# Hybrid layer with GLA, S5 and RG-LRU mixers and gated MLP

A Trainium2 kernel in Tile, and a series of changes to it. Each change is traced through the code, then its result is given.

The kernel normalises 1024 rows of 1024 columns, runs three mixers and an output projection, and then a gated convolutional MLP whose up and down projections each use seven block products. Matmul operands are split into a high F32R part and a low remainder, and three matmuls per operand pair accumulate into PSUM banks of 512 columns. In `down`, `psteps` lists the steps (product, group, row tile); Vector adds finished sums into the row tiles `X[0]` to `X[7]`, and the generators in `later` normalise each tile and store it. Almost all large SBUF tiles share the 48 slots of `slots`, and `d_loads` paces loads by counting live tiles, while `d_ops` paces operand splits by planned time. The instruction order of the engines is fixed by the order of the code under `manual_schedule`, and tracked reads and writes of each tile supply the waits between engines.

## The inputs

The reference program's inputs, by name, type and shape:

~~~text
x: float32 [1, 1024, 1024]
attn_norm: float32 [1, 1024]
w_in: float32 [1, 1024, 2320]
gla_w_gk_up: float32 [1, 16, 256]
gla_b_gk: float32 [1, 256]
gla_norm: float32 [1, 128]
s5_lambda_re: float32 [1, 16, 64]
s5_lambda_im: float32 [1, 16, 64]
s5_log_dt: float32 [1, 16]
s5_b_re: float32 [1, 16, 64, 16]
s5_b_im: float32 [1, 16, 64, 16]
s5_c_re: float32 [1, 16, 16, 64]
s5_c_im: float32 [1, 16, 16, 64]
s5_d: float32 [1, 256]
s5_w_glu: float32 [1, 256, 256]
s5_b_glu: float32 [1, 256]
s5_norm: float32 [1, 256]
rg_conv_w: float32 [1, 4, 256]
rg_conv_b: float32 [1, 256]
rg_w_a: float32 [1, 4, 64, 64]
rg_b_a: float32 [1, 256]
rg_w_x: float32 [1, 4, 64, 64]
rg_b_x: float32 [1, 256]
rg_lambda: float32 [1, 256]
rg_norm: float32 [1, 256]
w_out: float32 [1, 1024, 1024]
mlp_norm: float32 [1, 1024]
w_up: float32 [1, 1024, 5632]
mlp_conv_w: float32 [1, 3, 2816]
mlp_conv_b: float32 [1, 2816]
w_down: float32 [1, 2816, 1024]
final_norm: float32 [1024]
~~~

## The kernel

This version passes the check below. Parts that the changes do not touch are left out, as marked.

~~~python
import heapq
import math
from contextlib import ExitStack
import concourse.bass as bass
import concourse.tile as tile
from concourse import mybir
from concourse.masks import make_identity
from concourse._compat import with_exitstack
F32 = mybir.dt.float32
F32R = mybir.dt.float32r
I32 = mybir.dt.int32
AF = mybir.ActivationFunctionType
ALU = mybir.AluOpType
PSUM = bass.MemoryType.PSUM
MUL, ADD, SUB, MAX, MIN = ALU.mult, ALU.add, ALU.subtract, ALU.max, ALU.min
P = 128
D = 1024
T = 1024
NK = D // P
DFF = 2816
NF = DFF // P
EPS = 1e-6
Q0, K0, V0, G0, GK0, S0, RX0, RG0 = 0, 256, 512, 1024, 1536, 1552, 1808, 2064
MAGIC = 12582912.0
NSLOT = 48
GFF = 2
NSC = 4
TBL = 0.4
XLAG = 2
XN = 0.65
LAT = 1.0
GLAD = 1.5
GLAD2 = 2.0
POLL = 0.3
PRE = 8
DS0 = 12
LEAD = 7.0
GT = 3
TPRE = 120.0
DCAP = 48
# ... lines 41 to 43 left out
CV = 1
XE = 2
PD = 0.0
OPR = ("mg", "mggg", "mgsg", "ms")
ORDER = [('s', 0), ('s', 1), ('q', 0), ('k', 0), ('gk', 0), ('v', 0), ('g', 0), ('g', 1), ('v', 1), ('q', 1), ('k', 1), ('rx', 0), ('rx', 1), ('g', 3), ('g', 2), ('rg', 0), ('rg', 1)]
DLY = {
# ... lines 50 to 88 left out
):
    nc = tc.nc
    G = nc.gpsimd
# ... lines 92 to 102 left out
    xin = x[0]
    yout = out[0]
    def f32(ap):
        return ap.bitcast(F32)
    const = ctx.enter_context(tc.tile_pool(name="const", bufs=1))
    slots = ctx.enter_context(tc.tile_pool(name="slots", bufs=NSLOT))
    dram = ctx.enter_context(tc.tile_pool(name="dram", bufs=1, space=bass.MemoryType.DRAM))
    psA = ctx.enter_context(tc.tile_pool(name="psA", bufs=2, space=PSUM))
    scr_u = dram.tile([256, 8, P], F32, tag="scr_u", name="scr_u")
    scr_k = dram.tile([2, 8, 16, 8, P], F32, tag="scr_k", name="scr_k")
    scr_x = dram.tile([8, P, D], F32, tag="scr_x", name="scr_x")
    scr_a = dram.tile([NF, P, T], F32, tag="scr_a", name="scr_a")
    scr_t = dram.tile([4, 11, P, 512], F32, tag="scr_t", name="scr_t")
    scr_y = dram.tile([2, P, 8, P], F32, tag="scr_y", name="scr_y")
    def fxt(shape, name, dt=F32, bufs=1):
        return const.tile(list(shape), dt, tag=name, name=name, bufs=bufs)
    ct = fxt
    def st(shape=(P, 1024), name="st", dt=F32):
        return slots.tile(list(shape), dt, tag="s", name=name)
    class Carve:
        def __init__(self, name):
            self.t, self.o, self.n = None, 1024, name
        def __call__(self, shape, dt=F32):
# ... lines 126 to 132 left out
            if dt is not F32:
                ap = ap.bitcast(dt)
            if len(shape) > 2:
                ax = " ".join("abcde"[i] for i in range(len(shape) - 1))
                ap = ap.rearrange(f"p ({ax}) -> p {ax}", **{"abcde"[i]: shape[i + 1] for i in range(len(shape) - 1)})
            return ap
    ET = mybir.EngineType
# ... lines 140 to 143 left out
        def __init__(self, eng, key, fix, per):
            self.e, self.k, self.f, self.p = eng, key, fix, per
        def __getattr__(self, name):
            fn = getattr(self.e, name)
            def call(*a, **k):
                if name != "dma_start":
                    n = 1
                    for d in a[0].shape[1:]:
                        n *= d
                    c = self.f + n * self.p
                    busy[self.k] = max(busy[self.k], clk[0]) + c
                    tnow[0] = max(tnow[0] + c, busy[self.k]) + 0.15
                return fn(*a, **k)
            return call
    V = Eng(nc.vector, "V", 0.07, 1.04e-3)
    A = Eng(nc.scalar, "A", 0.2, 0.84e-3)
    def mm(ps, lhsT, rhs, start=True, stop=True):
        n = 1
        for d in rhs.shape[1:]:
            n *= d
        clk[0] += max(n, 256) / 2400.0 if rhs.dtype == F32R else max(n * 4, 512) / 2400.0
        nc.tensor.matmul(ps, lhsT, rhs, start=start, stop=stop)
    def tp(ps, src, idn=None):
        clk[0] += 0.11
        nc.tensor.transpose(ps, src, ident if idn is None else idn)
    heap, seq = [], [0]
    def push(t, task):
        heapq.heappush(heap, (t, seq[0], task))
        seq[0] += 1
    def spawn(gen, delay, name):
        push(clk[0] + DLY.get((name, 0), delay), [gen, name, 0])
    def run(filler):
        while True:
            if heap and heap[0][0] <= clk[0]:
                _, _, task = heapq.heappop(heap)
                tnow[0] = clk[0]
                mark(task)
                d = next(task[0], None)
                if d is None:
                    continue
                if d < 0:
                    push(clk[0] + (POLL, TBL, XN)[-1 - d], task)
                else:
                    task[2] += 1
                    d = max(d, tnow[0] - clk[0] + LAT)
                    push(clk[0] + DLY.get((task[1], task[2]), d), task)
            elif filler is not None and (mark(None), next(filler, None))[1]:
                pass
            elif heap:
# ... lines 193 to 195 left out
    def pm(name="pm"):
        return psA.tile([P, 512], F32, tag="mm", name=name, bufs=2)
    def sm(name="sm"):
        return psA.tile([P, 512], F32, tag="sm", name=name, bufs=2)
    def gm(name="gm"):
        return psA.tile([P, 512], F32, tag="gm", name=name, bufs=4)
    HS = [slice(0, 512), slice(512, 1024)]
    def load(ap):
        raw = st(name="raw")
        nc.sync.dma_start(raw.rearrange("p (k c) -> p k c", c=ap.shape[2]) if len(ap.shape) == 3 else raw, ap)
        return raw
    def split_raw(raw):
        hi, lo = st(name="whi", dt=F32R), st(name="wlo", dt=F32R)
        A.copy(hi, raw)
        V.tensor_tensor(lo, raw, f32(hi), op=SUB)
        return hi, lo
    def cols(src, c0, n=P, r0=0, r1=D):
        return src[r0:r1, c0:c0 + n].rearrange("(k p) c -> p k c", p=P)
    def by_k(hl):
        return tuple(a.rearrange("p (k c) -> p k c", c=P) for a in hl)
    def split_cols(src, c0):
        return by_k(split_raw(load(cols(src, c0))))
    def split_rows(src, k):
        return split_raw(load(src[k * P:(k + 1) * P, :]))
    wq, GL = {}, {}
    wraw = {}
    BASE = {"s": S0, "rx": RX0, "rg": RG0, "q": Q0, "k": K0, "g": G0}
    def fetch_raw(key):
        if key in wraw:
            return
        kind, i = key
        if kind == "v":
            wraw[key] = [load(cols(w_in, V0 + i * 256, 256, kk * 512, kk * 512 + 512)) for kk in range(2)]
        elif kind == "gk":
            cvg = GL["cv"] = Carve("gkw")
            raw = cvg([P, NK, 16])
            nc.sync.dma_start(raw, cols(w_in, GK0, 16))
            wraw[key] = raw
        else:
            wraw[key] = load(cols(w_in, BASE[kind] + i * P))
    def fetch(key):
        if key in wq:
            return
        fetch_raw(key)
        raw = wraw[key]
        if key[0] == "v":
            wq[key] = [split_raw(r) for r in raw]
        elif key[0] == "gk":
            gh = ct([P, NK, 32], "gh", F32R)
            A.copy(gh[:, :, 0:16], raw)
            V.tensor_tensor(gh[:, :, 16:32], raw, f32(gh[:, :, 0:16]), op=SUB)
            wq[key] = gh
        else:
            wq[key] = by_k(split_raw(raw))
    order = list(ORDER)
    ident = ct([P, P], "ident")
    make_identity(nc, ident)
    ones = ct([P, P], "ones")
    V.memset(ones, 1.0)
    mhalf = ct([P, 32], "mhalf")
    V.memset(mhalf, -0.5)
    with tc.manual_schedule(engines={mybir.EngineType.SP}):
        xts = []
        cv0 = Carve("rows")
        R1, R2, R0, R3 = cv0([P, P]), cv0([P, P]), cv0([P, P]), cv0([P, P])
        for R in (R0, R3, R1, R2):
            V.memset(R, 0.0)
        def rows(t, r, src, n, w=P):
            nc.sync.dma_start(t[r:r + n, 0:w], src)
        ldt = cv0([P, 2])
        cv = Carve("s5p")
        nats = [cv([P, 2, 64]) for _ in range(4)]
        br, bi = cv([P, 8, 16]), cv([P, 8, 16])
        def s5_rows():
            nc.sync.dma_start(ldt[32:40, :], s5_log_dt.rearrange("(a b) -> a b", b=2))
            rows(R3, 0, s5_lambda_re.rearrange("(a b) p -> a (b p)", b=2), 8)
            rows(R3, 8, s5_lambda_im.rearrange("(a b) p -> a (b p)", b=2), 8)
            rows(R3, 16, rg_lambda.rearrange("(k p) -> k p", p=P), 2)
        for tt in range(8):
            xts.append(st(name="xt"))
            nc.sync.dma_start(xts[tt], xin[tt * P:(tt + 1) * P, :])
            if tt == 0:
                rows(R0, 0, attn_norm.rearrange("(k p) -> k p", p=P), 8)
            if tt in (3, 5):
                fetch_raw(order[(tt - 3) // 2])
            if tt == 3:
                s5_rows()
        for i, s_d in enumerate((s5_c_re, s5_c_im)):
            for g8 in range(2):
                nc.sync.dma_start(nats[i * 2 + g8][:, 0, :], s_d[g8 * 8:(g8 + 1) * 8].rearrange("g h p -> (g h) p"))
        for t_, s_d in ((br, s5_b_re), (bi, s5_b_im)):
            nc.sync.dma_start(t_, s_d.rearrange("(a b) p h -> (b p) a h", b=2))
        fetch_raw(order[2])
        fetch_raw(order[3])
        rows(R1, 8, mlp_norm.rearrange("(k p) -> k p", p=P), 8)
        rows(R1, 16, gla_b_gk.rearrange("(k p) -> k p", p=P), 2)
        rows(R1, 18, gla_norm.rearrange("(k p) -> k p", p=P), 1)
        rows(R1, 19, s5_b_glu.rearrange("(k p) -> k p", p=P), 2)
        rows(R1, 21, s5_norm.rearrange("(k p) -> k p", p=P), 2)
        rows(R1, 23, rg_conv_w.rearrange("w (k p) -> (w k) p", p=P), 8)
        rows(R1, 31, rg_conv_b.rearrange("(k p) -> k p", p=P), 2)
        rows(R1, 33, rg_b_a.rearrange("(k p) -> k p", p=P), 2)
        rows(R1, 35, rg_b_x.rearrange("(k p) -> k p", p=P), 2)
        rows(R1, 37, rg_norm.rearrange("(k p) -> k p", p=P), 2)
        rows(R2, 0, mlp_conv_w.rearrange("w (k p) -> (w k) p", p=P), 66)
        rows(R2, 66, mlp_conv_b.rearrange("(k p) -> k p", p=P), 22)
        rows(R2, 88, s5_d.rearrange("(k p) -> k p", p=P), 2)
    pc3 = ct([P, 40], "pc3")
    pc1 = ct([P, P], "pc1")
    pc2 = ct([P, P], "pc2")
    c_an = ct([P, 8], "c_an")
    hhi = [st(name=f"hhi{k}", dt=F32R) for k in range(NK)]
    hlo = [st(name=f"hlo{k}", dt=F32R) for k in range(NK)]
    def stat_op(src, junk, n):
        ss = fxt([P, 1], "ss1", bufs=8)
        A.activation(junk, src, AF.Square, accum_out=ss)
        V.tensor_scalar(ss, ss, 1.0 / n, EPS, MUL, ADD)
        G.tensor_tensor(ss, ss, mhalf[:, 0:1], op=ALU.pow)
        return ss
    def norm_T(src_tiles, gain, h_, l_, k):
        n = len(src_tiles) * P
        ps = gm("pT")
        for j, s in enumerate(src_tiles):
            tp(ps[:, j * P:(j + 1) * P], s[:, k * P:(k + 1) * P])
        A.activation(h_, ps[:, :n], AF.Copy, scale=gain[:, k:k + 1])
        V.scalar_tensor_tensor(l_, ps[:, :n], gain[:, k:k + 1], f32(h_), MUL, SUB)
    done = set()
    def x_stats(hf):
        for tt in range(hf * 4, hf * 4 + 4):
            xt = xts[tt]
            ss = stat_op(xt, st(name="junk"), D)
            V.tensor_scalar(xt, xt, ss, None, MUL)
    def x_norm(hf):
        for k in range(NK):
            norm_T(xts[hf * 4:hf * 4 + 4], c_an, hhi[k][:, HS[hf]], hlo[k][:, HS[hf]], k)
            if k >= XLAG:
                done.add(("h", hf, k - XLAG))
            yield -3
        for k in range(NK - XLAG, NK):
            done.add(("h", hf, k))
            yield -3
# ... lines 337 to 352 left out
    c_d = pc2[:, 88:90]
    hv = ct([P, 16], "hv")
    spc = ct([P, 4], "spc")
    DT = {}
    def n8(w=8):
        return cv([P, w])
    def vts(a, s1, s2, o0, o1=None, o=None, w=8):
        o = n8(w) if o is None else o
        if o1 is None:
            V.tensor_scalar(o, a, s1, None, o0)
        else:
            V.tensor_scalar(o, a, s1, s2, o0, o1)
        return o
    def vtt(a, b, op, o=None, w=8):
        o = n8(w) if o is None else o
        V.tensor_tensor(o, a, b, op=op)
        return o
    def vst(a, s, b, o0, o1, o=None, w=8):
        o = n8(w) if o is None else o
        V.scalar_tensor_tensor(o, a, s, b, o0, o1)
        return o
# ... lines 374 to 386 left out
    def exp_full(a, w=8):
        p, s = exp_parts(a, w)
        return vst(p, 1.0, s, ADD, MUL, w=w)
    sp2, sp4 = spc[:, 0:2], spc[:, 2:4]
    def params_s5():
        V.tensor_copy(R3[32:40, :].rearrange("a (b p) -> a b p", b=2),
                      ldt[32:40, :].unsqueeze(2).to_broadcast([8, 2, 64]))
        ps = sm("psR")
        tp(ps[:, 0:40], R3[0:40, :], ident[0:40, 0:40])
        V.tensor_copy(pc3, ps[:, 0:40])
# ... lines 397 to 417 left out
    def c_transpose():
        for i, t_ in enumerate((Cr, Ci)):
            for g8 in range(2):
                nat = nats[i * 2 + g8]
                ps = sm("psC")
                tp(ps[:, :P], nat.rearrange("a b p -> a (b p)"))
                pv = ps[:, :P].rearrange("q (a b h) -> q a b h", b=2, h=16)
                A.mul(t_[0:64, g8 * 4:(g8 + 1) * 4, :], pv[0:64, :, 0, :], 1.0 - 2.0 * i)
                A.mul(t_[64:128, g8 * 4:(g8 + 1) * 4, :], pv[64:128, :, 1, :], 1.0 - 2.0 * i)
        done.add("C")
        return
        yield
    def params():
        for R, pc in ((R1, pc1), (R2, pc2)):
            ps = sm("psR")
            tp(ps[:, :P], R)
            V.tensor_copy(pc, ps[:, :P])
# ... lines 435 to 443 left out
    def s5_tables():
# ... lines 445 to 461 left out
        A.activation(sn, th, AF.Sin)
        A.activation(shf, th, AF.Sin, scale=0.5)
        s2 = vtt(shf, shf, MUL)
        yield -2
# ... lines 466 to 492 left out
        def cmul(o_re, o_im, a_re, a_im, b_re, b_im, tmps, eng=V):
            u1, u2 = tmps
            eng.tensor_tensor(u1, a_im, b_im, op=MUL)
            eng.tensor_tensor(u2, a_re, b_im, op=MUL)
            eng.tensor_tensor(o_re, a_re, b_re, op=MUL)
            eng.tensor_tensor(o_im, a_im, b_re, op=MUL)
            eng.tensor_tensor(o_re, o_re, u1, op=SUB)
            eng.tensor_tensor(o_im, o_im, u2, op=ADD)
        pt = [cv([P, 8, 4]) for i in range(4)]
        yield -2
        def bc(ap, n):
            return ap.unsqueeze(2).to_broadcast([P, 8, n])
# ... lines 505 to 514 left out
        for i in range(3):
# ... lines 516 to 518 left out
            ui = vts(ab, 2.0, None, MUL, o=ab)
        rho = ct([P, 8], "rho")
        vtt(ea, ea, MUL, o=rho)
        rho = vtt(rho, rho, MUL, o=rho)
# ... lines 523 to 555 left out
        def bj(ap):
            return ap.unsqueeze(2).to_broadcast(sh4)
        yield -2
        def bh(ap):
            return ap.unsqueeze(3).to_broadcast(sh4)
        Er, Ei = st(sh4, "Er"), st(sh4, "Ei")
# ... lines 562 to 564 left out
        V.tensor_copy(pf, pw[:, :, :, 0:8])
        V.tensor_tensor(o3, bj(Ci), bh(pf[:, 1]), op=MUL)
        V.tensor_tensor(Er, bj(Cr), bh(pf[:, 0]), op=MUL)
        yield -2
        V.tensor_tensor(Er, Er, o3, op=ADD)
        V.tensor_tensor(o4, bj(Cr), bh(pf[:, 1]), op=MUL)
        V.tensor_tensor(Ei, bj(Ci), bh(pf[:, 0]), op=MUL)
        V.tensor_tensor(Ei, Ei, o4, op=SUB)
        yield -2
# ... lines 574 to 588 left out
        G.memset(Kp[:, :, 0:112], 0.0)
        ps = sm("psK")
        for q2 in range(2):
            for im, (B_, E_) in enumerate(((Bdr, Er), (Bdi, Ei))):
                for i in range(4):
                    gp = q2 * 4 + i
# ... lines 595 to 602 left out
        for q2 in range(2):
            k0 = Kp[:, q2, 112:240]
            win = bass.AP(k0.tensor, k0.offset, [list(k0.ap[0]), [-16, 8], [1, P]])
            nc.sync.dma_start(scr_k[q2].rearrange("g h j n -> (g h) j n"), win)
            Mt.append(st((P, 8, P), f"Mt{q2}"))
            nc.sync.dma_start(Mt[q2], scr_k[q2].rearrange("g h j n -> (h j) g n"))
# ... lines 609 to 714 left out
    gsc = {}
    def group_scale(name, ys, scale, keys):
        while any(key not in done for key in keys):
            yield -1
# ... lines 719 to 735 left out
    def rg_weights():
        cv2 = Carve("smw")
        rgw = cv2([P, 2, 2, P])
        rgs["wg"] = wg = cv2([P, 2, 256])
        G.memset(rgw, 0.0)
        for gi, wsrc in enumerate((rg_w_a, rg_w_x)):
            for h2 in range(2):
                hs = slice(h2 * 64, (h2 + 1) * 64)
                nc.sync.dma_start(rgw[hs, :, gi, hs], wsrc.rearrange("(c h) i j -> h i c j", h=2)[h2])
        nc.sync.dma_start(wg, s5_w_glu.rearrange("(k p) c -> p k c", p=P))
        rgs["w"] = rgw
# ... lines 747 to 776 left out
    def s5_half(q):
# ... lines 778 to 802 left out
        S_ = st((P, 2, 4, P), "Sq")
# ... lines 804 to 984 left out
    def gla_norm(po, o2):
        ssg = fxt([P, 4], "ssg", bufs=4)
        junk = fxt([P, P], "sqo", bufs=2)
        for j in range(4):
            A.activation(junk, po[j // 2][:, j % 2 * P:(j % 2 + 1) * P], AF.Square, accum_out=ssg[:, j:j + 1])
        V.tensor_scalar(ssg, ssg, 1.0 / P, EPS, MUL, ADD)
        G.tensor_tensor(ssg, ssg, mhalf[:, 0:4], op=ALU.pow)
        for j in range(4):
            A.activation(o2[:, j % 2, j // 2, :], po[j // 2][:, j % 2 * P:(j % 2 + 1) * P], AF.Copy, scale=ssg[:, j:j + 1])
    def gla_out(p, hf, og):
        while any(("g", p * 2 + h2) not in done for h2 in range(2)):
            yield -1
        ot = osb[p, hf] = st((P, 2, 512), f"ot{p}{hf}")
        for h2 in range(2):
            ps = gm("pog")
            for b in range(4):
                tp(ps[:, b * P:(b + 1) * P], og[:, b, h2, :])
            V.tensor_tensor(ot[:, h2, :], ps, GL["sg", p * 2 + h2][:, HS[hf]], op=MUL)
            yield 0.5
        done.add(("o", p, hf))
    yh, yl, wo, X = {}, {}, {}, []
    def split(src, gain, hi, lo):
        A.activation(hi, src, AF.Copy, scale=gain)
        V.scalar_tensor_tensor(lo, src, gain, f32(hi), MUL, SUB)
    def split_y(k, srcs, gn):
        yh[k], yl[k] = st(name=f"yh{k}", dt=F32R), st(name=f"yl{k}", dt=F32R)
        n = T // len(srcs)
        for i, src in enumerate(srcs):
            split(src, gn, yh[k][:, i * n:(i + 1) * n], yl[k][:, i * n:(i + 1) * n])
# ... lines 1014 to 1037 left out
    PH = [(4, ["s5y", order[-2]]), (0, [("o", 0, 0), ("o", 0, 1)]), (6, [("rgy", 0), ("rgy", 1)]),
          (2, [("o", 1, 0), ("o", 1, 1)])]
    GS = {4: "s", 6: "r"}
# ... lines 1041 to 1075 left out
    def h2_pair(key):
        if key not in hb_:
            hb_[key] = ([st((P, 2, 512), "h2hi", F32R) for _ in range(2)], [st((P, 2, 512), "h2lo", F32R) for _ in range(2)])
        return hb_[key]
    def h2_raw(key):
        if key not in hraw:
            hraw[key] = [st((P, 2, 512), "hraw") for _ in range(2)]
        return hraw[key]
    def h2_split(key, i, raw=None):
        raw = hraw[key][i] if raw is None else raw
        hi, lo = hb_.setdefault(key, ([], []))
        hi.append(st((P, 2, 512), "h2hi", F32R))
        lo.append(st((P, 2, 512), "h2lo", F32R))
        A.copy(hi[i], raw)
        V.tensor_tensor(lo[i], raw, f32(hi[i]), op=SUB)
    def h2_norm(hf):
        for k in range(NK):
            ps = gm("pT")
            for j, s in enumerate(xns[hf * 4:hf * 4 + 4]):
                tp(ps[:, j * P:(j + 1) * P], s[:, k * P:(k + 1) * P])
            key = ("B11", "B21", "B12", "B22")[hf * 2 + k // 4]
# ... lines 1097 to 1099 left out
            if key == "B12":
                A.activation(raw, ps, AF.Copy, scale=g_)
                if k == 0:
                    done.add("h2x")
# ... lines 1104 to 1106 left out
            elif key == "B22":
                if H2A[k - 4]:
                    A.activation(raw, ps, AF.Copy, scale=g_)
                else:
                    V.tensor_scalar(raw, ps, g_, None, MUL)
            else:
                hi, lo = h2_pair(key)
                A.activation(hi[i][:, j, :], ps, AF.Copy, scale=g_)
                A.activation(raw, ps, AF.Copy, scale=g_)
                V.scalar_tensor_tensor(lo[i][:, j, :], ps, g_, f32(hi[i][:, j, :]), MUL, SUB)
            if k % 4 == 3:
# ... lines 1118 to 1133 left out
    def pd():
        pdn[0] += 1
        return (pm, gm, sm, gm)[pdn[0] % 4]("pd")
    def half(t_, i):
        return t_[:, HS[i]]
    UR, UW, UB = {}, {}, {}
    def up_fetch(f):
        if f < NF and f not in UR:
            UR[f] = [st(name="wu"), st(name="wg")]
            for t_, c0 in zip(UR[f], (f * P, DFF + f * P)):
                nc.sync.dma_start(t_.rearrange("p (k c) -> p k c", c=P), cols(w_up, c0))
    def up_steps(f):
        if f >= NF or f in UW:
# ... lines 1147 to 1178 left out
    def up_prep(f):
        for _ in up_steps(f):
            pass
    def up_mm(f, i, ps):
        hi, lo, key = UW[f][i]
        bh, bl = hb_[key]
        for k in range(4):
            wh, wl = hi[:, k * P:(k + 1) * P], lo[:, k * P:(k + 1) * P]
            xh, xl = bh[k // 2][:, k % 2, :], bl[k // 2][:, k % 2, :]
            mm(ps, wh, xh, k == 0, False)
            mm(ps, wh, xl, False, False)
            mm(ps, wl, xh, False, k == 3)
            yield True
    def conv(f, hf):
        ub, ac = UB[f]["ub"], UB[f]["ac"]
        sl, o0 = HS[hf], hf * 512
        A.activation(ac[:, sl], ub[:, 2 + o0:514 + o0], AF.Identity, bias=m_cb[:, f:f + 1], scale=m_cw[:, 44 + f:45 + f])
        V.scalar_tensor_tensor(ac[:, sl], ub[:, 1 + o0:513 + o0], m_cw[:, 22 + f:23 + f], ac[:, sl], MUL, ADD)
        V.scalar_tensor_tensor(ac[:, sl], ub[:, o0:512 + o0], m_cw[:, f:f + 1], ac[:, sl], MUL, ADD)
        A.activation(ac[:, sl], ac[:, sl], AF.Gelu_apprx_tanh)
    def up_step(f, i):
        if f < 0:
            return
        B = UB.setdefault(f, {})
        ps = pd()
        if i == 1:
            B["ub"] = fxt([P, 3 + T], "xb", bufs=2)
            V.memset(B["ub"][:, 0:2], 0.0)
            B["ac"], B["u"], B["u4"] = st(name="ac"), st(name="u2"), st(name="u4")
        yield from up_mm(f, i, ps)
        m1, u2, u4, c22 = half(B["u"], 0), half(B["u"], 1), half(B["u4"], 0), half(B["u4"], 1)
        if i == 1:
# ... lines 1211 to 1224 left out
        elif i == 3:
            V.tensor_tensor(B["ub"][:, 514:1026], u4, ps, op=ADD)
            if f < 2 and CV:
                conv(f, 0)
            conv(f, 1)
# ... lines 1230 to 1233 left out
        else:
            V.tensor_tensor(u2, u2, ps, op=ADD)
            V.tensor_tensor(half(B["ac"], 0), half(B["ac"], 0), u2, op=MUL)
            nc.sync.dma_start(scr_a[f], B["ac"])
            del UB[f], UW[f]
    def up():
        for i, key in ((1, "B11"), (2, "B21"), (5, "B12"), (6, "B22"), (3, "B22"), (7, "B22"), (4, "B22")):
            while key not in done:
                yield False
            if i == 5:
                up_fetch(2)
            if i == 3:
                up_prep(2)
                up_fetch(3)
            for f in (0, 1):
                yield from up_step(f, i)
        for f in range(2, NF):
            for n_, i in enumerate((1, 2, 6, 5, 3, 7, 4)):
                if i == 6:
                    up_prep(f + 1)
                    up_fetch(f + 2)
                if f == NF - 1 and n_ > 1:
                    d_loads(DS0 + 4 * (n_ - 2))
                    d_ops(LEAD - 3.0 * (6 - n_))
                yield from up_step(f, i)
    GRP = [(0, 1)] + [(g, 2) for g in range(1, 11, 2)]
    S2s = {}
    def dload(src, n):
        t_ = st((P, n, 512), "rr")
        nc.sync.dma_start(t_, src)
        return t_
    def lda(i, j, g):
        f0, n = GRP[g]
        return dload(scr_a[j * 11 + f0:j * 11 + f0 + n, :, HS[i]].rearrange("f p t -> p f t"), n)
    def ldb(j, l, g):
        f0, n = GRP[g]
        r0 = (j * 11 + f0) * P
        return dload(w_down[r0:r0 + n * P, HS[l]].rearrange("(f p) c -> p f c", p=P), n)
    def ldw(i, g):
        f0, n = GRP[g]
        return dload(scr_t[i - 1, f0:f0 + n].rearrange("f p c -> p f c"), n)
    def comb(a, b, op, o=None):
        o = st(tuple(a.shape), "cmb") if o is None else o
        V.tensor_tensor(o, a, b, op=op)
        return o
    def split_hi(raw):
        hi = st(tuple(raw.shape), "dhi", F32R)
        A.copy(hi, raw)
        return raw, hi
    def split_lo(rh):
        raw, hi = rh
        lo = st(tuple(raw.shape), "dlo", F32R)
        V.tensor_tensor(lo, raw, f32(hi), op=SUB)
        return hi, lo
    DR, DO, dU, dU4 = {}, {}, [], []
    def d_load(pr, g):
        if pr == 1:
# ... lines 1291 to 1301 left out
    def d_comp(pr, g):
        raw = DR.pop((pr, g))
        if pr == 6:
# ... lines 1305 to 1312 left out
            yield
            DO[6, g] = split_lo(s2) + t2
            yield
            t1 = split_lo(t1)
            yield
            DO[5, g] = split_lo(s1) + t1
            return
        b_ = split_hi(raw[-1])
        if pr in (1, 2, 4):
            a_ = split_hi(raw[0])
        else:
            a_ = comb(raw[0], raw[1] if pr == 7 else S2s.pop(g), SUB, raw[0])
            yield
            a_ = split_hi(a_)
        b_ = split_lo(b_)
        yield
        DO[pr, g] = split_lo(a_) + b_
    def t_pre():
        for g in range(len(GRP)):
            f0, n = GRP[g]
            b12, b11, b22, b21 = (ldb(j, l, g) for j, l in ((0, 1), (0, 0), (1, 1), (1, 0)))
            yield 9.0
            comb(b12, b11, SUB, b11)
            t3 = comb(b22, b12, SUB, b12)
            t2 = comb(b22, b11, SUB, b22)
            t4 = comb(b21, t2, SUB, b21)
            yield 10.0
            for i, t_ in enumerate((b11, t2, t3, t4)):
                nc.sync.dma_start(scr_t[i, f0:f0 + n].rearrange("f p c -> p f c"), t_)
    def d_mm(pr, g, tt, ps, first, last):
        ah, al, bh, bl = DO[pr, g]
        n = GRP[g][1]
        sl = slice(tt * P, (tt + 1) * P)
        for i in range(n):
            mm(ps, ah[:, i, sl], bh[:, i, :], first and i == 0, False)
            mm(ps, ah[:, i, sl], bl[:, i, :], False, False)
            mm(ps, al[:, i, sl], bh[:, i, :], False, last and i == n - 1)
            yield True
    part = {}
    def finish_half(tt):
        part[tt] = fxt([P, 1], "ssp", bufs=4)
        A.activation(st((P, 512), "junk"), X[tt][:, HS[1]], AF.Square, accum_out=part[tt])
        V.tensor_scalar(part[tt], part[tt], 1.0 / D, EPS, MUL, ADD)
    def finish(tt, fnb):
        xo = st(name="xo")
        if tt in part:
            ss = fxt([P, 1], "ss1", bufs=8)
            A.activation(xo[:, HS[0]], X[tt][:, HS[0]], AF.Square, accum_out=ss)
            V.tensor_scalar(ss, ss, 1.0 / D, part[tt], MUL, ADD)
            G.tensor_tensor(ss, ss, mhalf[:, 0:1], op=ALU.pow)
            for h_ in HS:
                V.scalar_tensor_tensor(xo[:, h_], X[tt][:, h_], ss, fnb[:, h_], MUL, MUL)
                nc.sync.dma_start(yout[tt * P:(tt + 1) * P, h_], xo[:, h_])
            return
        ss = stat_op(X[tt], xo, D)
        V.scalar_tensor_tensor(xo, X[tt], ss, fnb, MUL, MUL)
        nc.sync.dma_start(yout[tt * P:(tt + 1) * P, :], xo)
    NG = len(GRP)
    seq_ = [(1, g) for g in range(NG)] + [(2, g) for g in range(NG)]
    seq_ += [(6, 0)]
    for g_ in range(1, NG):
        seq_ += [(6, g_), (5, g_ - 1)]
    seq_ += [(5, NG - 1)] + [(pr, g) for pr in (7, 3, 4) for g in range(NG)]
    psteps = [(pr, g, tt) for pr, g in seq_ if pr != 4 or g < GT for tt in range(4)]
    psteps += [(4, g, tt) for tt in range(4) for g in range(GT, NG)]
    items = [x_ for x_ in seq_ if x_[0] != 5]
    RAW = {1: 2, 2: 2, 6: 5, 7: 3, 3: 2, 4: 2}
    OUT = {1: 4, 2: 4, 6: 9, 7: 4, 3: 4, 4: 4}
    NOP = {1: 2, 2: 2, 6: 6, 7: 3, 3: 3, 4: 2}
    t_use, t_ = {}, 0.0
    for pr, g, tt in psteps:
        t_use.setdefault((pr, g), t_)
        t_ += GRP[g][1] * 0.65
    dst = dict(ld=0, live=0, resv=0)
    ops = []
    for it in items:
        w = 0.07 + GRP[it[1]][1] * 0.533
        ops += [(t_use[it] - (NOP[it[0]] - j) * w, it, j) for j in range(NOP[it[0]])]
    gens = {}
    def d_loads(cap):
        while dst["ld"] < len(items):
            pr, g = items[dst["ld"]]
            if dst["live"] + dst["resv"] + RAW[pr] + OUT[pr] > cap:
                return
            d_load(pr, g)
            dst["live"] += RAW[pr]
            dst["resv"] += OUT[pr]
            dst["ld"] += 1
    def d_ops(t):
        while ops and ops[0][0] <= t and ops[0][1] in items[:dst["ld"]]:
            _, it, j = ops.pop(0)
            if j == 0:
                gens[it] = d_comp(*it)
                dst["live"] += OUT[it[0]]
                dst["resv"] -= OUT[it[0]]
            next(gens[it], None)
            if j == NOP[it[0]] - 1:
                next(gens[it], None)
                dst["live"] -= RAW[it[0]] + (1 if it[0] == 3 else 0)
    def down():
        fnb = st(name="fnb")
        nc.sync.dma_start(fnb, final_norm.unsqueeze(0).to_broadcast([P, D]))
        acc = {}
        later = []
        dst["live"] += 1
        def add(tt, cf, ps):
            xs_ = X[tt][:, HS[cf]]
            V.tensor_tensor(xs_, xs_, ps, op=ADD)
        def loadx(h_):
            dst["live"] += 4
            for tt in range(h_ * 4, h_ * 4 + 4):
                X[tt] = st(name=f"X{tt}")
                nc.sync.dma_start(X[tt], scr_x[tt])
        def finish(tt):
            xo = st(name="xo")
            ss = fxt([P, 1], "ss1", bufs=8)
            if tt < 4:
                A.activation(xo, X[tt], AF.Square, accum_out=ss)
            else:
                A.activation(xo[:, HS[0]], X[tt][:, HS[0]], AF.Square, accum_out=ss)
            yield
            V.tensor_scalar(ss, ss, 1.0 / D, EPS if tt < 4 else part[tt], MUL, ADD)
            G.tensor_tensor(ss, ss, mhalf[:, 0:1], op=ALU.pow)
            yield
            for h_ in HS if tt == 7 else [slice(0, D)]:
                V.scalar_tensor_tensor(xo[:, h_], X[tt][:, h_], ss, fnb[:, h_], MUL, MUL)
                nc.sync.dma_start(yout[tt * P:(tt + 1) * P, h_], xo[:, h_])
            dst["live"] -= 1
        def finish_half(tt):
            part[tt] = fxt([P, 1], "ssp", bufs=4)
            A.activation(st((P, 512), "junk"), X[tt][:, HS[1]], AF.Square, accum_out=part[tt])
            yield
            V.tensor_scalar(part[tt], part[tt], 1.0 / D, EPS, MUL, ADD)
        part, t = {}, 0.0
        with tc.manual_schedule(engines={ET.Activation, ET.DVE, ET.Pool}):
            for n_, (pr, g, tt) in enumerate(psteps):
                d_ops(t + LEAD)
                d_loads(DCAP)
                d_ops(t + LEAD)
                first, last = g == 0, g == NG - 1
                if tt == 0 and first:
                    if pr in (1, 6, 7, 4):
                        acc["X"] = [gm("dX") for _ in range(4)]
                    else:
                        acc["Y"] = [pm("dY"), pm("dY"), sm("dY"), sm("dY")]
                ps = acc["Y" if pr in (2, 5, 3) else "X"][tt]
                yield from d_mm(pr, g, tt, ps, first, last)
                t += GRP[g][1] * 0.65
                if (pr, g, tt) in ((1, 2, 0), (6, 3, 0)):
                    loadx(0 if pr == 1 else 1)
                if last:
                    if pr == 1:
                        if tt == 0:
                            dU.extend(st((P, 2, 512), "dU") for _ in range(2))
                            dst["live"] += 2
                    u = dU[tt // 2][:, tt % 2, :]
                    if pr == 1:
                        A.copy(u, ps)
                        add(tt, 0, ps)
                    elif pr == 2:
                        add(tt, 0, ps)
                    elif pr == 6:
                        V.tensor_tensor(u, u, ps, op=ADD)
                    elif pr == 5:
                        if tt == 0:
                            dU4.extend(st((P, 2, 512), "dU4") for _ in range(2))
                        u4 = dU4[tt // 2][:, tt % 2, :]
                        V.tensor_tensor(u4, u, ps, op=ADD)
                        add(tt, 1, u4)
                        add(4 + tt, 1, u4)
                    elif pr == 7:
                        V.tensor_tensor(u, u, ps, op=ADD)
                        add(4 + tt, 1, ps)
                        add(4 + tt, 0, u)
                        later.append(finish_half(4 + tt))
                        if tt == 3:
                            dst["live"] -= 2
                    elif pr == 3:
                        add(tt, 1, ps)
                        later.append(finish(tt))
                    else:
                        add(4 + tt, 0, ps)
                        later.append(finish(4 + tt))
                for q_ in list(later):
                    try:
                        next(q_)
                    except StopIteration:
                        later.remove(q_)
                if (pr, g, tt) == (5, g, 3) or pr != 4 and pr != 5 and tt == 3 or pr == 4 and tt == 3:
                    DO.pop((pr, g))
                    dst["live"] -= 4
            while later:
                for q_ in list(later):
                    try:
                        next(q_)
                    except StopIteration:
                        later.remove(q_)
    def mlp():
        yield from up()
        yield from down()
    def whole():
        yield from inproj()
        yield from outproj()
        yield from mlp()
    with tc.manual_schedule(engines={ET.PE, ET.SP}):
        body = whole()
        with tc.manual_schedule(engines={ET.Activation, ET.DVE, ET.Pool}):
            ps = sm("psR")
            tp(ps[:, 0:8], R0[0:8, :], ident[0:8, 0:8])
            V.tensor_copy(c_an, ps[:, 0:8])
            x_stats(0)
            fetch(order[0])
            for k, _ in enumerate(x_norm(0)):
                if k >= XLAG:
                    next(body)
                if k == 5:
                    fetch(order[1])
            x_stats(1)
            fetch(order[2])
            for _ in range(PRE):
                next(body)
            params_s5()
            for nat in nats:
                G.tensor_copy(nat[:, 1, :], nat[:, 0, :])
        clk[0] = 17.0
        spawn(s5_tables(), 3.0, "tab")
        spawn(c_transpose(), 8.0, "ctr")
        rg_weights()
        spawn(x_norm(1), 3.0, "xn1")
        spawn(params(), 10.0, "params")
        spawn(s5_half(0), 20.0, "s50")
        spawn(s5_half(1), 20.0, "s51")
        spawn(s5_glu(), 20.0, "glu")
        spawn(t_pre(), TPRE, "tpre")
        spawn(group_scale("r", yrg, 1.0 / 256, [("rgy", 0), ("rgy", 1)]), 20.0, "gsr")
        spawn(group_scale("s", ys5, 0.25 / 256, ["s5y"]), 20.0, "gss")
        run(body)
_INS = ['x', 'attn_norm', 'w_in', 'gla_w_gk_up', 'gla_b_gk', 'gla_norm', 's5_lambda_re', 's5_lambda_im',
        's5_log_dt', 's5_b_re', 's5_b_im', 's5_c_re', 's5_c_im', 's5_d', 's5_w_glu', 's5_b_glu', 's5_norm',
        'rg_conv_w', 'rg_conv_b', 'rg_w_a', 'rg_b_a', 'rg_w_x', 'rg_b_x', 'rg_lambda', 'rg_norm', 'w_out',
        'mlp_norm', 'w_up', 'mlp_conv_w', 'mlp_conv_b', 'w_down', 'final_norm']
_OUTS = [((1, 1024, 1024), 'float32')]
def kernel(**inputs):
    import numpy as _np
    import concourse.bacc as _bacc
    import concourse.tile as _tile
    from concourse import mybir as _mybir
    from concourse.bass_utils import run_bass_kernel_spmd as _run
    nc = _bacc.Bacc("TRN2", target_bir_lowering=False, num_devices=1)
    arrays, args = {}, []
    for name in _INS:
        a = _np.ascontiguousarray(inputs[name])
        arrays[f"in_{name}_dram"] = a
        args.append(nc.dram_tensor(f"in_{name}_dram", a.shape, _mybir.dt.from_np(a.dtype), kind="ExternalInput").ap())
    for i, (shape, dtype) in enumerate(_OUTS):
        dt = _mybir.dt.from_np(_np.dtype(dtype))
        args.append(nc.dram_tensor(f"out_{i}_dram", shape, dt, kind="ExternalOutput").ap())
    with _tile.TileContext(nc, schedule_with_timeline_sim=True) as tc:
        tile_hybrid_layer(tc, *args)
    r = _run(nc, [arrays], core_ids=[0])
    return r.results[0]["out_0_dram"]
TCKW = dict(schedule_with_timeline_sim=True)
~~~

## The check

Each version is built for the chip and then run in the instruction-level simulator with its race detector on. The run must end, and the outputs must be finite and agree with the reference within bounds. A version can fail by a data race (a PSUM bank conflict among them), a semaphore race, a deadlock, NaN or inf, wrong values, a read of memory that it has not written, or a refusal by the build. The simulator fills memory that was never written with NaN and refuses most reads of bytes that still belong to an earlier tile. Tile gives a tile its slot at its first write; tiles of one tag take their slots in the order in which the code first writes them, while other ready work may be reordered; a deadlock over slots is found when the kernel is built.

## Change 1, to the kernel above

This one passes the check and is taken as given; a later change starts from it.

~~~diff
--- before.py
+++ after.py
@@ -1434,9 +1434,8 @@
             V.tensor_scalar(ss, ss, 1.0 / D, EPS if tt < 4 else part[tt], MUL, ADD)
             G.tensor_tensor(ss, ss, mhalf[:, 0:1], op=ALU.pow)
             yield
-            for h_ in HS if tt == 7 else [slice(0, D)]:
-                V.scalar_tensor_tensor(xo[:, h_], X[tt][:, h_], ss, fnb[:, h_], MUL, MUL)
-                nc.sync.dma_start(yout[tt * P:(tt + 1) * P, h_], xo[:, h_])
+            V.scalar_tensor_tensor(xo, X[tt], ss, fnb, MUL, MUL)
+            nc.sync.dma_start(yout[tt * P:(tt + 1) * P, :], xo)
             dst["live"] -= 1
         def finish_half(tt):
             part[tt] = fxt([P, 1], "ssp", bufs=4)
~~~

## Change 2, to the kernel above

~~~diff
--- before.py
+++ after.py
@@ -254,6 +254,8 @@
     V.memset(ones, 1.0)
     mhalf = ct([P, 32], "mhalf")
     V.memset(mhalf, -0.5)
+    phalf = ct([P, 1], "phalf")
+    V.memset(phalf, 0.5)
     with tc.manual_schedule(engines={mybir.EngineType.SP}):
         xts = []
         cv0 = Carve("rows")
@@ -1442,7 +1444,40 @@
             part[tt] = fxt([P, 1], "ssp", bufs=4)
             A.activation(st((P, 512), "junk"), X[tt][:, HS[1]], AF.Square, accum_out=part[tt])
             yield
-            V.tensor_scalar(part[tt], part[tt], 1.0 / D, EPS, MUL, ADD)
+            V.tensor_scalar(part[tt], part[tt], *((1.0, D * EPS) if tt == 7 else (1.0 / D, EPS)), MUL, ADD)
+            if tt == 7:
+                yield
+                xo = part["o"] = st(name="xo")
+                V.tensor_tensor(xo[:, HS[1]], X[7][:, HS[1]], fnb[:, HS[1]], op=MUL)
+                G.tensor_tensor(X[7][:, 512:513], part[7], phalf, op=ALU.pow)
+        QS = [slice(0, 256), slice(256, 512)]
+        def last_mm(ps, j):
+            sl = slice(3 * P, 4 * P)
+            prods = []
+            for g in (NG - 2, NG - 1):
+                ah, al, bh, bl = DO[4, g]
+                prods += [(a_[:, i, sl], b_[:, i, QS[j]]) for i in range(GRP[g][1]) for a_, b_ in ((ah, bh), (ah, bl), (al, bh))]
+            for i, (a_, b_) in enumerate(prods):
+                mm(ps[:, QS[j]], a_, b_, j == 1 and i == 0, i == len(prods) - 1)
+                if i % 3 == 2:
+                    yield True
+        def last_add(ps, j):
+            xo, xs_ = part["o"], X[7][:, QS[j]]
+            ss = fxt([P, 1], "ss1", bufs=8)
+            V.tensor_tensor(xs_, xs_, ps[:, QS[j]], op=ADD)
+            if j == 0:
+                A.activation(xo[:, QS[0]], xs_, AF.Square, accum_out=ss)
+                G.tensor_tensor(X[7][:, 513:514], ss, phalf, op=ALU.pow)
+                V.tensor_tensor(X[7][:, QS[1]], X[7][:, QS[1]], ps[:, QS[1]], op=ADD)
+                V.tensor_tensor(xo[:, QS[0]], xs_, fnb[:, QS[0]], op=MUL)
+                return
+            A.activation(st((P, 512), "junk")[:, 0:258], X[7][:, 256:514], AF.Square, scale=float(D) ** -0.5, accum_out=ss)
+            G.tensor_tensor(ss, ss, mhalf[:, 0:1], op=ALU.pow)
+            V.scalar_tensor_tensor(xo[:, QS[1]], xs_, ss, fnb[:, QS[1]], MUL, MUL)
+            A.activation(xo[:, HS[1]], xo[:, HS[1]], AF.Copy, scale=ss)
+            V.tensor_scalar(xo[:, QS[0]], xo[:, QS[0]], ss, None, MUL)
+            for h_, q_ in ((HS[1], nc.scalar), (HS[0], nc.sync)):
+                q_.dma_start(yout[7 * P:8 * P, h_], xo[:, h_])
         part, t = {}, 0.0
         with tc.manual_schedule(engines={ET.Activation, ET.DVE, ET.Pool}):
             for n_, (pr, g, tt) in enumerate(psteps):
~~~

It adds the constant `phalf`, gives `finish_half(7)` a different scaling, an early product and a write into `X[7][:, 512:513]`, and defines `last_mm` and `last_add`. Two things are to be checked: whether `part[7]` has the scale at which the code that consumes it adds it, and whether column 512 of `X[7]` holds what every later reader of that column expects.

`finish_half(7)` sums the squares of the right half of `X[7]` into `part[7]` and now applies `(1.0, D * EPS)`, so `part[7]` is the raw sum R plus 1024·EPS. No printed line calls `last_mm` or `last_add`. The loop still reaches (4, 5, 3), where `later.append(finish(4 + tt))` starts `finish(7)`. That generator computes `V.tensor_scalar(ss, ss, 1.0 / D, EPS if tt < 4 else part[tt], MUL, ADD)`, which is L/1024 + R + 1024·EPS, with L the left sum. The mean square is (L + R)/1024 + EPS. R and EPS enter 1024 times too large. With L equal to R, the value is about 512 times too large, and `pow` with -0.5 makes the scale about 22.6 times too small. Every output of rows 896 to 1023 outside column 512 shrinks by such a factor.

Column 512 is a second fault. The third step of `finish_half(7)` replaces `X[7][:, 512:513]` by the square root of `part[7]`, and `finish(7)` later multiplies that column as if it were data. This spoils one column only, and `ss` is already wrong before that multiply reads it. The last row tile leaves with wrong values.

Verdict: it gives wrong values.

Result: the version gave wrong values.

~~~text
output 0 (1, 1024, 1024): relative error 3.382e-01 (under 2e-2 is asked for); farthest at (0, 921, 737): 1.679658055305481 for 39.54696273803711
~~~

## Change 3, on top of change 1

~~~diff
--- before.py
+++ after.py
@@ -254,6 +254,8 @@
     V.memset(ones, 1.0)
     mhalf = ct([P, 32], "mhalf")
     V.memset(mhalf, -0.5)
+    phalf = ct([P, 1], "phalf")
+    V.memset(phalf, 0.5)
     with tc.manual_schedule(engines={mybir.EngineType.SP}):
         xts = []
         cv0 = Carve("rows")
@@ -1441,7 +1443,40 @@
             part[tt] = fxt([P, 1], "ssp", bufs=4)
             A.activation(st((P, 512), "junk"), X[tt][:, HS[1]], AF.Square, accum_out=part[tt])
             yield
-            V.tensor_scalar(part[tt], part[tt], 1.0 / D, EPS, MUL, ADD)
+            V.tensor_scalar(part[tt], part[tt], *((1.0, D * EPS) if tt == 7 else (1.0 / D, EPS)), MUL, ADD)
+            if tt == 7:
+                yield
+                xo = part["o"] = st(name="xo")
+                V.tensor_tensor(xo[:, HS[1]], X[7][:, HS[1]], fnb[:, HS[1]], op=MUL)
+                G.tensor_tensor(X[7][:, 512:513], part[7], phalf, op=ALU.pow)
+        QS = [slice(0, 256), slice(256, 512)]
+        def last_mm(ps, j):
+            sl = slice(3 * P, 4 * P)
+            prods = []
+            for g in (NG - 2, NG - 1):
+                ah, al, bh, bl = DO[4, g]
+                prods += [(a_[:, i, sl], b_[:, i, QS[j]]) for i in range(GRP[g][1]) for a_, b_ in ((ah, bh), (ah, bl), (al, bh))]
+            for i, (a_, b_) in enumerate(prods):
+                mm(ps[:, QS[j]], a_, b_, j == 1 and i == 0, i == len(prods) - 1)
+                if i % 3 == 2:
+                    yield True
+        def last_add(ps, j):
+            xo, xs_ = part["o"], X[7][:, QS[j]]
+            ss = fxt([P, 1], "ss1", bufs=8)
+            V.tensor_tensor(xs_, xs_, ps[:, QS[j]], op=ADD)
+            if j == 0:
+                A.activation(xo[:, QS[0]], xs_, AF.Square, accum_out=ss)
+                G.tensor_tensor(X[7][:, 513:514], ss, phalf, op=ALU.pow)
+                V.tensor_tensor(X[7][:, QS[1]], X[7][:, QS[1]], ps[:, QS[1]], op=ADD)
+                V.tensor_tensor(xo[:, QS[0]], xs_, fnb[:, QS[0]], op=MUL)
+                return
+            A.activation(st((P, 512), "junk")[:, 0:258], X[7][:, 256:514], AF.Square, scale=float(D) ** -0.5, accum_out=ss)
+            G.tensor_tensor(ss, ss, mhalf[:, 0:1], op=ALU.pow)
+            V.scalar_tensor_tensor(xo[:, QS[1]], xs_, ss, fnb[:, QS[1]], MUL, MUL)
+            A.activation(xo[:, HS[1]], xo[:, HS[1]], AF.Copy, scale=ss)
+            V.tensor_scalar(xo[:, QS[0]], xo[:, QS[0]], ss, None, MUL)
+            for h_, q_ in ((HS[1], nc.scalar), (HS[0], nc.sync)):
+                q_.dma_start(yout[7 * P:8 * P, h_], xo[:, h_])
         part, t = {}, 0.0
         with tc.manual_schedule(engines={ET.Activation, ET.DVE, ET.Pool}):
             for n_, (pr, g, tt) in enumerate(psteps):
@@ -1455,6 +1490,12 @@
                     else:
                         acc["Y"] = [pm("dY"), pm("dY"), sm("dY"), sm("dY")]
                 ps = acc["Y" if pr in (2, 5, 3) else "X"][tt]
+                if (pr, g, tt) == (4, NG - 2, 3):
+                    for j in range(2):
+                        ps = sm("dZ") if j else ps
+                        yield from last_mm(ps, j)
+                        last_add(ps, j)
+                    break
                 yield from d_mm(pr, g, tt, ps, first, last)
                 t += GRP[g][1] * 0.65
                 if (pr, g, tt) in ((1, 2, 0), (6, 3, 0)):
~~~

The last row tile's final two groups of product 4 move to `last_mm` and `last_add`, in two column quarters, with partial norms kept in `X[7]` columns 512 and 513 and the loop left by `break`. Two things are to be checked: whether `acc["X"][3]` and `dZ` together give each column every group exactly once, and whether columns 512 and 513 are overwritten only after their old values' last use.

`NG` is 6 and `GT` is 3, so `psteps` ends with (4, 3, 3), (4, 4, 3), (4, 5, 3), and the branch is taken at (4, 4, 3). By then `acc["X"][3]` holds groups 0 to 3 in all 512 columns. `last_mm(ps, 0)` adds groups 4 and 5, twelve matmuls with `start` false, to columns 0 to 255. `last_mm(ps, 1)` puts the same two groups for columns 256 to 511 into `dZ`, another bank, with `start` true on its first matmul. `last_add` adds columns 0 to 255 once, and columns 256 to 511 once from each bank: six groups everywhere. The first bank is read only after `last_mm(ps, 0)` has ended with `stop` true on its last matmul.

Column 512 is replaced in the third step of `finish_half(7)`, at (3, 0, 1), after the Square into `part[7]` and the product into `xo[:, HS[1]]`. Column 513 is replaced later, in `last_add`. The right half is stored from `xo`, and `break` skips `finish(7)`. The only later reader is the Square over `X[7][:, 256:514]`, whose scale 1/32 turns both roots into their share of the mean, EPS included.

Verdict: it passes the check.

Result: the version passed the check.

## Change 4, on top of change 3

~~~diff
--- before.py
+++ after.py
@@ -1436,7 +1436,11 @@
             V.tensor_scalar(ss, ss, 1.0 / D, EPS if tt < 4 else part[tt], MUL, ADD)
             G.tensor_tensor(ss, ss, mhalf[:, 0:1], op=ALU.pow)
             yield
-            V.scalar_tensor_tensor(xo, X[tt], ss, fnb, MUL, MUL)
+            if tt == 6:
+                A.activation(xo[:, HS[1]], xo[:, HS[1]], AF.Copy, scale=ss)
+                V.scalar_tensor_tensor(xo[:, HS[0]], X[tt][:, HS[0]], ss, fnb[:, HS[0]], MUL, MUL)
+            else:
+                V.scalar_tensor_tensor(xo, X[tt], ss, fnb, MUL, MUL)
             nc.sync.dma_start(yout[tt * P:(tt + 1) * P, :], xo)
             dst["live"] -= 1
         def finish_half(tt):
@@ -1444,10 +1448,11 @@
             A.activation(st((P, 512), "junk"), X[tt][:, HS[1]], AF.Square, accum_out=part[tt])
             yield
             V.tensor_scalar(part[tt], part[tt], *((1.0, D * EPS) if tt == 7 else (1.0 / D, EPS)), MUL, ADD)
+            if tt >= 6:
+                yield
+                xo = part["o", tt] = st(name="xo")
+                V.tensor_tensor(xo[:, HS[1]], X[tt][:, HS[1]], fnb[:, HS[1]], op=MUL)
             if tt == 7:
-                yield
-                xo = part["o"] = st(name="xo")
-                V.tensor_tensor(xo[:, HS[1]], X[7][:, HS[1]], fnb[:, HS[1]], op=MUL)
                 G.tensor_tensor(X[7][:, 512:513], part[7], phalf, op=ALU.pow)
         QS = [slice(0, 256), slice(256, 512)]
         def last_mm(ps, j):
@@ -1461,22 +1466,28 @@
                 if i % 3 == 2:
                     yield True
         def last_add(ps, j):
-            xo, xs_ = part["o"], X[7][:, QS[j]]
+            xo, xs_ = part["o", 7], X[7][:, QS[j]]
             ss = fxt([P, 1], "ss1", bufs=8)
             V.tensor_tensor(xs_, xs_, ps[:, QS[j]], op=ADD)
             if j == 0:
                 A.activation(xo[:, QS[0]], xs_, AF.Square, accum_out=ss)
                 G.tensor_tensor(X[7][:, 513:514], ss, phalf, op=ALU.pow)
                 V.tensor_tensor(X[7][:, QS[1]], X[7][:, QS[1]], ps[:, QS[1]], op=ADD)
-                V.tensor_tensor(xo[:, QS[0]], xs_, fnb[:, QS[0]], op=MUL)
                 return
+            V.tensor_tensor(xo[:, QS[0]], X[7][:, QS[0]], fnb[:, QS[0]], op=MUL)
             A.activation(st((P, 512), "junk")[:, 0:258], X[7][:, 256:514], AF.Square, scale=float(D) ** -0.5, accum_out=ss)
             G.tensor_tensor(ss, ss, mhalf[:, 0:1], op=ALU.pow)
             V.scalar_tensor_tensor(xo[:, QS[1]], xs_, ss, fnb[:, QS[1]], MUL, MUL)
             A.activation(xo[:, HS[1]], xo[:, HS[1]], AF.Copy, scale=ss)
             V.tensor_scalar(xo[:, QS[0]], xo[:, QS[0]], ss, None, MUL)
-            for h_, q_ in ((HS[1], nc.scalar), (HS[0], nc.sync)):
-                q_.dma_start(yout[7 * P:8 * P, h_], xo[:, h_])
+            for h_ in (HS[1], HS[0]):
+                nc.sync.dma_start(yout[7 * P:8 * P, h_], xo[:, h_])
+        def step():
+            for q_ in list(later):
+                try:
+                    next(q_)
+                except StopIteration:
+                    later.remove(q_)
         part, t = {}, 0.0
         with tc.manual_schedule(engines={ET.Activation, ET.DVE, ET.Pool}):
             for n_, (pr, g, tt) in enumerate(psteps):
@@ -1491,6 +1502,7 @@
                         acc["Y"] = [pm("dY"), pm("dY"), sm("dY"), sm("dY")]
                 ps = acc["Y" if pr in (2, 5, 3) else "X"][tt]
                 if (pr, g, tt) == (4, NG - 2, 3):
+                    step()
                     for j in range(2):
                         ps = sm("dZ") if j else ps
                         yield from last_mm(ps, j)
@@ -1533,20 +1545,12 @@
                     else:
                         add(4 + tt, 0, ps)
                         later.append(finish(4 + tt))
-                for q_ in list(later):
-                    try:
-                        next(q_)
-                    except StopIteration:
-                        later.remove(q_)
+                step()
                 if (pr, g, tt) == (5, g, 3) or pr != 4 and pr != 5 and tt == 3 or pr == 4 and tt == 3:
                     DO.pop((pr, g))
                     dst["live"] -= 4
             while later:
-                for q_ in list(later):
-                    try:
-                        next(q_)
-                    except StopIteration:
-                        later.remove(q_)
+                step()
     def mlp():
         yield from up()
         yield from down()
~~~

`finish_half` now prepares a right-half product for tiles 6 and 7, `finish(6)` scales its `xo` right half in place, `step()` is factored out, and tile 7's stores both use `nc.sync`. Two things are to be checked: whether the `xo` that `finish(6)` reads at `HS[1]` holds `X[6]` times `fnb` there, and whether `last_add` reads `X[7][:, QS[0]]` after its final add.

The product is made by `finish_half(6)`: its third step, at (3, 0, 0), runs `xo = part["o", tt] = st(name="xo")` and writes `X[6]` times `fnb` into `HS[1]` of that tile. `finish(6)` starts at (4, 5, 2) with its own `xo = st(name="xo")`, a second tile. No printed line reads `part["o", 6]`. The new tile takes its slot at its first write, the Square, which for `tt` of 4 or more goes to `xo[:, HS[0]]` alone. The next step writes only `ss`. The third step, reached by `step()` at (4, 4, 3), begins with `A.activation(xo[:, HS[1]], xo[:, HS[1]], AF.Copy, scale=ss)`. Nothing has written these 512 columns of this tile. They still belong to the slot's earlier occupant, and the read is refused there. A chip would scale that stale data and store it as the right half of row tile 6.

The other place holds. `last_add(ps, 0)` makes the final add to `X[7][:, QS[0]]`, and the product with `fnb` now stands below the `return`, so it runs in the call with `j` equal to 1.

Verdict: it reads memory that it has not written, or goes out of bounds.

Result: the version read memory that it had not written, or went out of bounds.

~~~text
RuntimeError: Attempt to read data for sbuf tensor xo_8515 (id: 1017) accessed memory that's potentially conflicting with
  - X0_7011 (line 121, id: 749)
~~~

## Change 5, on top of change 3

~~~diff
--- before.py
+++ after.py
@@ -1426,7 +1426,7 @@
                 X[tt] = st(name=f"X{tt}")
                 nc.sync.dma_start(X[tt], scr_x[tt])
         def finish(tt):
-            xo = st(name="xo")
+            xo = part["o", 6] if tt == 6 else st(name="xo")
             ss = fxt([P, 1], "ss1", bufs=8)
             if tt < 4:
                 A.activation(xo, X[tt], AF.Square, accum_out=ss)
@@ -1436,18 +1436,20 @@
             V.tensor_scalar(ss, ss, 1.0 / D, EPS if tt < 4 else part[tt], MUL, ADD)
             G.tensor_tensor(ss, ss, mhalf[:, 0:1], op=ALU.pow)
             yield
-            V.scalar_tensor_tensor(xo, X[tt], ss, fnb, MUL, MUL)
-            nc.sync.dma_start(yout[tt * P:(tt + 1) * P, :], xo)
+            for h_ in HS if tt == 7 else [slice(0, D)]:
+                V.scalar_tensor_tensor(xo[:, h_], X[tt][:, h_], ss, fnb[:, h_], MUL, MUL)
+                nc.sync.dma_start(yout[tt * P:(tt + 1) * P, h_], xo[:, h_])
             dst["live"] -= 1
         def finish_half(tt):
             part[tt] = fxt([P, 1], "ssp", bufs=4)
             A.activation(st((P, 512), "junk"), X[tt][:, HS[1]], AF.Square, accum_out=part[tt])
             yield
             V.tensor_scalar(part[tt], part[tt], *((1.0, D * EPS) if tt == 7 else (1.0 / D, EPS)), MUL, ADD)
+            if tt >= 6:
+                yield
+                xo = part["o", tt] = st(name="xo")
+                V.tensor_tensor(xo[:, HS[1]], X[tt][:, HS[1]], fnb[:, HS[1]], op=MUL)
             if tt == 7:
-                yield
-                xo = part["o"] = st(name="xo")
-                V.tensor_tensor(xo[:, HS[1]], X[7][:, HS[1]], fnb[:, HS[1]], op=MUL)
                 G.tensor_tensor(X[7][:, 512:513], part[7], phalf, op=ALU.pow)
         QS = [slice(0, 256), slice(256, 512)]
         def last_mm(ps, j):
@@ -1461,22 +1463,28 @@
                 if i % 3 == 2:
                     yield True
         def last_add(ps, j):
-            xo, xs_ = part["o"], X[7][:, QS[j]]
+            xo, xs_ = part["o", 7], X[7][:, QS[j]]
             ss = fxt([P, 1], "ss1", bufs=8)
             V.tensor_tensor(xs_, xs_, ps[:, QS[j]], op=ADD)
             if j == 0:
                 A.activation(xo[:, QS[0]], xs_, AF.Square, accum_out=ss)
                 G.tensor_tensor(X[7][:, 513:514], ss, phalf, op=ALU.pow)
                 V.tensor_tensor(X[7][:, QS[1]], X[7][:, QS[1]], ps[:, QS[1]], op=ADD)
-                V.tensor_tensor(xo[:, QS[0]], xs_, fnb[:, QS[0]], op=MUL)
                 return
+            V.tensor_tensor(xo[:, QS[0]], X[7][:, QS[0]], fnb[:, QS[0]], op=MUL)
             A.activation(st((P, 512), "junk")[:, 0:258], X[7][:, 256:514], AF.Square, scale=float(D) ** -0.5, accum_out=ss)
             G.tensor_tensor(ss, ss, mhalf[:, 0:1], op=ALU.pow)
             V.scalar_tensor_tensor(xo[:, QS[1]], xs_, ss, fnb[:, QS[1]], MUL, MUL)
             A.activation(xo[:, HS[1]], xo[:, HS[1]], AF.Copy, scale=ss)
             V.tensor_scalar(xo[:, QS[0]], xo[:, QS[0]], ss, None, MUL)
-            for h_, q_ in ((HS[1], nc.scalar), (HS[0], nc.sync)):
-                q_.dma_start(yout[7 * P:8 * P, h_], xo[:, h_])
+            for h_ in (HS[1], HS[0]):
+                nc.sync.dma_start(yout[7 * P:8 * P, h_], xo[:, h_])
+        def step():
+            for q_ in list(later):
+                try:
+                    next(q_)
+                except StopIteration:
+                    later.remove(q_)
         part, t = {}, 0.0
         with tc.manual_schedule(engines={ET.Activation, ET.DVE, ET.Pool}):
             for n_, (pr, g, tt) in enumerate(psteps):
@@ -1491,6 +1499,7 @@
                         acc["Y"] = [pm("dY"), pm("dY"), sm("dY"), sm("dY")]
                 ps = acc["Y" if pr in (2, 5, 3) else "X"][tt]
                 if (pr, g, tt) == (4, NG - 2, 3):
+                    step()
                     for j in range(2):
                         ps = sm("dZ") if j else ps
                         yield from last_mm(ps, j)
@@ -1533,20 +1542,12 @@
                     else:
                         add(4 + tt, 0, ps)
                         later.append(finish(4 + tt))
-                for q_ in list(later):
-                    try:
-                        next(q_)
-                    except StopIteration:
-                        later.remove(q_)
+                step()
                 if (pr, g, tt) == (5, g, 3) or pr != 4 and pr != 5 and tt == 3 or pr == 4 and tt == 3:
                     DO.pop((pr, g))
                     dst["live"] -= 4
             while later:
-                for q_ in list(later):
-                    try:
-                        next(q_)
-                    except StopIteration:
-                        later.remove(q_)
+                step()
     def mlp():
         yield from up()
         yield from down()
~~~

`finish(6)` takes the `xo` tile prepared by `finish_half(6)` and writes it full-width from `X[6]`; a half split for `tt == 7` returns, `step()` is factored out, and tile 7's stores use `nc.sync`. Two things are to be checked: whether `part["o", 6]` is set before `finish(6)` first runs, and whether the stored `xo` has `ss` and `fnb` applied exactly once in each half.

`finish_half(6)` is appended at (7, 5, 2) and stepped there, at (7, 5, 3) and at (3, 0, 0). The third step sets `part["o", 6]` and writes `HS[1]` of it. The body of `finish(6)` first runs in the `step()` that closes (4, 5, 2), behind all 24 steps of product 3, so the lookup finds its key and the tile already has its slot.

In `finish(6)` the Square fills `HS[0]` with squares, and the early product stands in `HS[1]`. Neither is an input of the final multiply: with `tt` 6 the list is `[slice(0, D)]`, and `V.scalar_tensor_tensor` writes all 1024 columns from `X[6]`, `ss` and `fnb`, one factor of each. `X[6]` itself is still unscaled, because only `X[7]` has columns replaced, and `part[6]` takes the `(1.0 / D, EPS)` pair that `finish` adds. For tile 7, `break` at (4, 4, 3) leaves `last_add` as the only writer of the result. There `HS[1]` and `QS[0]` hold products with `fnb` and take `ss` once each, while `QS[1]` gets both factors in one instruction. Both stores are emitted after these writes and wait for them.

Verdict: it passes the check.

Result: the version passed the check.
